# A change to a kernel

A Trainium2 kernel in raw Bass. Each change is traced through the code before it is run; then its result is given, and at the end why.

## The inputs

From the reference program:

~~~python
D_MODEL = 2048
BATCH = 1
SEQ = 256
DEPTH = 1
CHUNK = 64
D_MIX = D_MODEL
HG_WIDTH = D_MIX // 2
HG_EXPAND = 128
HG_HEADS = HG_WIDTH // HG_EXPAND
HG_DK = HG_EXPAND
HG_DV = HG_WIDTH // HG_HEADS
MLA_WIDTH = D_MIX - HG_WIDTH
V_DIM = 128
MLA_HEADS = MLA_WIDTH // V_DIM
QK_NOPE = 128
QK_ROPE = 64
QK_DIM = QK_NOPE + QK_ROPE
Q_LORA = 512
KV_LORA = 512
ROPE_THETA = 10000.0
Q_BLOCK = 128
ATTN_SCALE = QK_DIM ** -0.5
D_FF = ((8 * D_MODEL // 3 + 255) // 256) * 256
NORM_EPS = 1e-6
IN_SIZES = (HG_WIDTH, HG_WIDTH, HG_WIDTH, HG_WIDTH, Q_LORA, KV_LORA, QK_ROPE)
D_IN = sum(IN_SIZES)
IN_SPLITS = tuple(int(v) for v in np.cumsum(IN_SIZES)[:-1])
kernel_name = "hymba_style_hgrn2_mla_swiglu"
_drawn_inputs = setup_inputs
def setup_inputs(seed: int = 0) -> dict:
    key = jax.random.key(seed)
    ks = jax.random.split(key, 17)
    f32 = jnp.float32
    def nrm(k, shape, fan_in):
        return jax.random.normal(k, shape, f32) * (fan_in ** -0.5)
    def gain(k, shape):
        return 1.0 + 0.02 * jax.random.normal(k, shape, f32)
    x = jax.random.normal(ks[0], (BATCH, SEQ, D_MODEL), f32)
    offset = jax.random.randint(ks[1], (BATCH, 1), 0, 4096, dtype=jnp.int32)
    positions = offset + jnp.arange(SEQ, dtype=jnp.int32)[None, :]
    return {
        "x": x,
        "positions": positions,
        "attn_norm_w": gain(ks[2], (DEPTH, D_MODEL)),
        "w_in": nrm(ks[3], (DEPTH, D_MODEL, D_IN), D_MODEL),
        "hgrn_lb": 0.5 * jax.random.normal(ks[4], (DEPTH + 1, HG_HEADS * HG_DK), f32),
        "hgrn_norm_w": gain(ks[5], (DEPTH, HG_DV)),
        "mla_q_norm_w": gain(ks[6], (DEPTH, Q_LORA)),
        "w_uq": nrm(ks[7], (DEPTH, Q_LORA, MLA_HEADS * QK_DIM), Q_LORA),
        "mla_kv_norm_w": gain(ks[8], (DEPTH, KV_LORA)),
        "w_ukv": nrm(ks[9], (DEPTH, KV_LORA, MLA_HEADS * (QK_NOPE + V_DIM)), KV_LORA),
        "q_head_norm_w": gain(ks[10], (DEPTH, QK_DIM)),
        "k_head_norm_w": gain(ks[11], (DEPTH, QK_DIM)),
        "w_out": nrm(ks[12], (DEPTH, D_MIX, D_MODEL), D_MIX),
        "ffn_norm_w": gain(ks[13], (DEPTH, D_MODEL)),
        "w_gate_up": nrm(ks[14], (DEPTH, D_MODEL, 2 * D_FF), D_MODEL),
        "w_down": nrm(ks[15], (DEPTH, D_FF, D_MODEL), D_FF),
    }
def setup_inputs(seed=0):
    import zlib
    import numpy as np
    out = dict(_drawn_inputs(seed))
    spreads = {}
    factors = {'attn_norm_w': 4.244,
     'hgrn_norm_w': 5.691,
     'mla_q_norm_w': 8.0,
     'mla_kv_norm_w': 8.0,
     'q_head_norm_w': 8.0,
     'k_head_norm_w': 8.0,
     'ffn_norm_w': 11.998}
    for name, (base, spread) in spreads.items():
        noise = np.random.default_rng([zlib.crc32(name.encode()), seed]).standard_normal(out[name].shape)
        drawn = base * np.exp(spread * noise) if base else spread * noise
        out[name] = __import__('jax').numpy.asarray(drawn.astype(out[name].dtype))
    for name, factor in factors.items():
        out[name] = (out[name] * factor).astype(out[name].dtype)
    return out
~~~

## The kernel

This version passes the check below. Parts that the changes do not touch are left out, as marked.

~~~python
from contextlib import ExitStack
import numpy as np
import concourse.bass as bass
from concourse import mybir
F32 = mybir.dt.float32
F32R = mybir.dt.float32r
I32 = mybir.dt.int32
ALU = mybir.AluOpType
ACT = mybir.ActivationFunctionType
AX = mybir.AxisListType
P = 128
D = 2048
SEQ = 256
NT = SEQ // P
CHUNK = 64
KT = D // P
HG = 1024
GH = 4
GW = GH * P
LORA = 512
HEADS = 8
NOPE, ROPE = 128, 64
QK = NOPE + ROPE
HALF = ROPE // 2
D_FF = 5632
NB = 512
EPS = 1e-6
SCALE = float(QK) ** -0.5
MASKED = -1e30
LEVELS = 6
RING = 4
LEAD = 3
GRAN = 1024
SIDE = 4
LAT_COLS = (384, 384, 320)
LAT_PIECES = ((0, 0, 384, 0, 0), (1, 0, 128, 0, 384), (1, 128, 256, 1, 0), (2, 0, 256, 1, 256), (2, 256, ROPE, 2, 0))
V_ATTN, V_FFN, V_QN, V_KVN, V_HG, V_ROWS = 0, KT, 2 * KT, 2 * KT + 4, 2 * KT + 8, 2 * KT + 9
def main_blocks():
    def rows(n, first=0):
        return [first + P * k for k in range(n)]
    w, at = [], 4 * HG
    for n, cols in enumerate(LAT_COLS):
        w.append(("lat", n, "w_in", at, cols, rows(KT), 2))
        at += cols
    w.append(("hq", 0, "w_in", 0, GW, rows(KT), 2))
    w.append(("hf", 0, "w_in", HG, GW, rows(KT), 2))
    heavy = [("hi", 0, 2 * HG), ("hg", 0, 3 * HG), ("hq", 1, GW), ("hf", 1, HG + GW)]
    for j in range(HEADS // 2):
        w.append(("uq", j, "w_uq", 2 * QK * j, 2 * QK, rows(LORA // P), 2))
        w.append(("ukv", j, "w_ukv", NB * j, NB, rows(LORA // P), 2))
        kind, g, c0 = heavy[j]
        w.append((kind, g, "w_in", c0, GW, rows(KT), 2))
    w.append(("hi", 1, "w_in", 2 * HG + GW, GW, rows(KT), 2))
    w.append(("hg", 1, "w_in", 3 * HG + GW, GW, rows(KT), 2))
    w += [("out1", c, "w_out", NB * c, NB, rows(8, HG) + rows(4), 2) for c in range(4)]
    w += [("out2", c, "w_out", NB * c, NB, rows(4, GW), 2) for c in range(4)]
    return w
BLOCKS = main_blocks()
GRANULES = [(b, k, blk[6]) for b, blk in enumerate(BLOCKS) for k in range(0, len(blk[5]), blk[6])]
G0 = len(GRANULES)
END = {blk[:2]: 1 + max(g for g, x in enumerate(GRANULES) if x[0] == b) for b, blk in enumerate(BLOCKS)}
BLOCK_OF = {blk[:2]: b for b, blk in enumerate(BLOCKS)}
NFF = D_FF // NB
GU = 2 * KT // 2
DOWN_KT = D_FF // P
DN = DOWN_KT // 2
G1 = G0 + NFF * GU
def schedule():
    s = [(-LEAD, ("vec", 0))] + [(j - LEAD, ("x", j)) for j in range(8)]
    s += [(5, ("r1a",)), (6, ("r1b",)), (7, ("vec", 1))]
    s += [(END[("lat", n)], ("lat_in", n)) for n in range(3)]
    for i in range(2):
        e = END[("lat", i + 1)]
        s += [(e + 1, ("lat_a", i)), (e + 2, ("lat_b", i)), (e + 4, ("lat_t", i, 0)), (e + 4, ("lat_t", i, 1))]
    s += [(10, ("angles",)), (11, ("sines",)), (13, ("lb_a", 0)), (14, ("lb_b", 0))]
    s += [(e + 1, ("kr_a",)), (e + 3, ("kr_b",))]
    for j in range(HEADS // 2):
        e = END[("uq", j)]
        s += [(e, ("q_a", j)), (e + 1, ("q_b", j)), (e + 3, ("q_t", j))]
        e = END[("ukv", j)]
        s += [(e, ("k_a", j)), (e + 1, ("k_b", j)), (e + 3, ("k_t", j))]
        for h in (2 * j, 2 * j + 1):
            p = e + 5 + 3 * (h % 2)
            s += [(p, ("scores", h)), (p + 1, ("softmax", h)), (p + 3, ("probs_t", h)), (p + 5, ("attend", h))]
    for g in range(2):
        e = END[("hf", g)]
        s += [(END[("hq", g)], ("hq", g)), (e, ("hf_a", g)), (e + 1, ("hf_b", g))]
        s += [(e + 2, ("turn", g, 0, t)) for t in range(NT)]
        s += [(e + 3, ("turn", g, n, t)) for n in (1, 2) for t in range(NT)]
        p = e + 5
        s += [(p, ("pairs", g, 0))]
        for l in range(1, LEVELS + 1):
            s += [(p, ("lev_a", g, l)), (p + 1, ("lev_b", g, l)), (p + 3, ("pairs", g, l))]
            p += 3 - (g and l % 2)
        s += [(p + 1, ("join_a", g)), (p + 2, ("join_b", g)), (p + 4, ("join7", g)), (p + 5, ("join_c", g)),
              (p + 7, ("join8", g))]
        if not g:
            s += [(p + 9, ("lb_a", 1)), (p + 10, ("lb_b", 1))]
        s += [(END[("hi", g)], ("hi", g)), (END[("hg", g)], ("hg", g))]
        p = max(p + 9, END[("hg", g)] + 2)
        s += [(p, ("o_a", g)), (p + 1, ("o_b", g))]
        p = max(p + 4, END[("ukv", HEADS // 2 - 1)])
        s += [(p, ("o_t", g, 0)), (p, ("o_t", g, 1))]
    for c in range(4):
        s += [(END[("out1", c)], ("out1", c))]
        e = END[("out2", c)]
        s += [(e, ("out2", c)), (e + 2, ("x2", c, 0)), (e + 2, ("x2", c, 1))]
    e = END[("out2", 3)]
    s += [(e + 3, ("r2a",)), (e + 4, ("r2b",))]
    return sorted(s, key=lambda x: x[0])
SCHEDULE = schedule()
MT = [(k + 8) % 12 for k in range(12)]
def loads(g):
    return g // RING + 1
def steps_at(position):
    return [step for p, step in SCHEDULE if p == position]
def side_uses(step):
    kind = step[0]
    if kind in ("x", "x2", "lat_t", "o_t"):
        return [(step, "dve")]
    if kind in ("vec", "turn", "probs_t", "join7", "join8"):
        return [(step, "act")]
    if kind in ("q_t", "k_t"):
        return [(step + (0,), "act"), (step + (1,), "act")]
    if kind in ("pairs", "o_a"):
        return [(step + (t,), "dve") for t in range(NT)]
    if kind in ("scores", "attend"):
        return [(step, "dve")]
    return []
USES = [u for _, step in SCHEDULE for u in side_uses(step)]
USE = {key: n for n, (key, _) in enumerate(USES)}
GIVEN, _given = {}, {"act": 0, "dve": 0}
for _, _step in SCHEDULE:
    if _step[0] != "o_a":
        for _key, _engine in side_uses(("o_a", _step[1]) if _step[0] == "o_b" else _step):
            _given[_engine] += 1
            GIVEN[USE[_key]] = _given[_engine]
SPLITS = [step for _, step in SCHEDULE if step[0] in ("x", "x2", "lat_t", "o_t", "attend")]
SPLIT = {step: n for n, step in enumerate(SPLITS)}
RMS = [step for _, step in SCHEDULE if step[0] in ("r1a", "lat_a", "q_a", "k_a", "o_a", "r2a")]
def squares_of(step):
    return {"r1a": 8, "lat_a": 2, "kr_a": 2, "q_a": 4, "k_a": 4, "o_a": NT * GH, "out2": NT}.get(step[0], 0)
SQUARES = {}
for _, _step in SCHEDULE:
    SQUARES[_step] = sum(squares_of(s) for s in SQUARES) + squares_of(_step)
def split_needed(g):
    b, k, n = GRANULES[g]
    kind, i = BLOCKS[b][:2]
    if (kind, i) == ("lat", 0):
        return SPLIT[("x", k // 2)] + 1
    if kind == "uq":
        return SPLIT[("lat_t", 0, 1)] + 1
    if kind == "ukv":
        return SPLIT[("lat_t", 1, 1)] + 1
    if kind == "out1":
        return max(SPLIT[("attend", HEADS - 1)], SPLIT[("o_t", 0, 1)]) + 1
    if kind == "out2":
        return SPLIT[("o_t", 1, 1)] + 1
    return SPLIT[("x", 7)] + 1
def hybrid_layer(nc, x, positions, attn_norm_w, w_in, hgrn_lb, hgrn_norm_w, mla_q_norm_w, w_uq, mla_kv_norm_w,
                 w_ukv, q_head_norm_w, k_head_norm_w, w_out, ffn_norm_w, w_gate_up, w_down, out):
    weights = {"w_in": w_in[0], "w_uq": w_uq[0], "w_ukv": w_ukv[0], "w_out": w_out[0]}
    w_gu = w_gate_up[0]
    w_dn = w_down[0]
    x_v = x[0].rearrange("(t p) d -> p t d", p=P)
    out_v = out[0].rearrange("(t p) d -> p t d", p=P)
    with ExitStack() as ctx:
        def sb(name, shape, dt=F32, where=ctx):
            return where.enter_context(nc.sbuf_tensor(name, shape, dt))
        def sem(name):
            return ctx.enter_context(nc.semaphore(name))
        raw = sb("raw", [P, RING, GRAN])
        w_hi = sb("w_hi", [P, RING, GRAN], F32R)
        w_lo = sb("w_lo", [P, RING, GRAN], F32R)
        hT_hi = sb("hT_hi", [P, KT, SEQ], F32R)
        hT_lo = sb("hT_lo", [P, KT, SEQ], F32R)
        X = sb("X", [P, NT, D])
        ident = sb("ident", [P, P])
        vec_cols = sb("vec_cols", [P, V_ROWS])
        junk = sb("junk", [P, QK])
        stat = sb("stat", [P, 72])
        r_in = stat[:, 0:2]
        r_ffn = stat[:, 2:4]
        sumsq = stat[:, 4:12]
        std = stat[:, 12:20]
        inv = stat[:, 20:28]
        sumsq_kr = stat[:, 28:30]
# ... lines 188 to 195 left out
        def mb(name, shape, dt=F32):
            return sb(name, shape, dt, mix)
        mT_hi = mb("mT_hi", [P, 12, SEQ], F32R)
        mT_lo = mb("mT_lo", [P, 12, SEQ], F32R)
        lat = mb("lat", [P, NT, LORA])
        stage = mb("stage", [P, 2, NT, 2, QK])
        stage_r = mb("stage_r", [P, 2, NT, 2, ROPE])
        rot = mb("rot", [P, 4, NT, 2, HALF])
        qTr = mb("qTr", [P, HEADS // 2, SEQ])
        kTr = mb("kTr", [P, HEADS // 2, SEQ])
        val = mb("val", [P, NT, HEADS, P])
# ... lines 207 to 223 left out
        hq = lat
# ... lines 225 to 231 left out
        E = mb("E", [P, 2, GH * SEQ])
# ... lines 233 to 245 left out
        main = [[ctx.enter_context(nc.psum_tensor(f"main{p}{t}", [P, NB], F32)) for t in range(NT)] for p in range(2)]
        side = [ctx.enter_context(nc.psum_tensor(f"side{n}", [P, NB], F32)) for n in range(SIDE)]
# ... lines 248 to 263 left out
        s_dchain = sem("s_dchain")
        s_lat = sem("s_lat")
        s_sq = sem("s_sq")
        s_mean = sem("s_mean")
        s_std = sem("s_std")
        s_inv = sem("s_inv")
# ... lines 270 to 289 left out
        FF = len(BLOCKS)
        DOWN = FF + 2 * NFF
        PG, PU = FF % 2, (FF + 1) % 2
        def taken(b):
            return NT * (b // 2 + 1)
        def bank(n):
            return side[n % SIDE]
        N_SMALL = 7
        N_IDENT = 2
        N_CONST = 2 + 3 + 1 + 3 * LEVELS + 1 + 2 + HALF
        @block.sync
        def _(sp):
            def slot_free(g):
                sp.wait_ge(s_hi, g - RING + 1)
                sp.wait_ge(s_lo, g - RING + 1)
            def load_x(c):
                sp.dma_start(X[:, :, c * NB:(c + 1) * NB], x_v[:, :, c * NB:(c + 1) * NB]).then_inc(s_x[c], 16)
            sp.dma_start(vec_rows[0:KT, :], attn_norm_w.rearrange("a (k p) -> (a k) p", p=P)).then_inc(s_attn, 16)
            load_x(0)
            for g, (b, k, n) in enumerate(GRANULES):
# ... lines 310 to 313 left out
                dst = raw[:, g % RING, 0:n * cols].rearrange("p (k c) -> p k c", k=n)
                sp.dma_start(dst, src).then_inc(s_raw[g % RING], 16)
                if g < 3:
                    load_x(g + 1)
# ... lines 318 to 340 left out
        def _(pool):
            made = [0]
            def done(ins):
                made[0] += 1
                ins.then_inc(s_const, 1)
            def settle():
                pool.wait_ge(s_const, made[0])
            done(pool.memset(ident[:, :], 0.0))
            settle()
            done(pool.affine_select(out=ident[:, :], in_=ident[:, :], compare_op=ALU.not_equal, fill=1.0, base=0,
                                    pattern=[[-1, P]], channel_multiplier=1))
            pool.dma_start(lb[:, :, :], hgrn_lb[:, 0:GW].partition_broadcast(P)).then_inc(s_lbin, 16)
            done(pool.memset(mask_add[:, :], 0.0))
            settle()
# ... lines 355 to 381 left out
            pool.wait_ge(s_side, USE[("join8", 0)] + 1)
            pool.dma_start(lb[:, :, :], hgrn_lb[:, GW:2 * GW].partition_broadcast(P)).then_inc(s_lbin, 16)
            pool.wait_ge(s_side, USE[("scores", HEADS - 1)] + 1)
            pool.dma_start(X[:, :, :], x_v).then_inc(s_xagain, 16)
        @block.scalar
        def _(act):
            activation = nc.scalar.activation
            copy = nc.scalar.copy
            def convert(slot, load, g, n=GRAN):
                act.wait_ge(s_raw[slot], 16 * load)
                if not isinstance(g, int) or g >= RING:
                    act.wait_ge(s_used, g - RING + 1)
                copy(w_hi[:, slot, 0:n], raw[:, slot, 0:n]).then_inc(s_hi, 1)
            def block_banks(kind, i):
                act.wait_ge(s_used, END[(kind, i)])
                b = BLOCK_OF[(kind, i)]
                return main[b % 2], s_taken[b % 2]
            def filled(key):
                act.wait_ge(s_side, USE[key] + 1)
                return bank(USE[key])
            n_squares = [0]
            def square(src, total, **kw):
                if n_squares[0]:
                    act.wait_ge(s_sq, n_squares[0])
                n_squares[0] += 1
                n = src.shape[-1]
                activation((junk if n <= QK else wide_junk)[:, 0:n], src, ACT.Square, accum_out=total, **kw).then_inc(s_sq, 1)
            def sums_free(step):
                if RMS.index(step):
                    act.wait_ge(s_mean, RMS.index(step))
            def root(step, n):
                i = RMS.index(step)
                act.wait_ge(s_mean, i + 1)
                activation(guess[:, 0:n], std[:, 0:n], ACT.Ln).then_inc(s_std, 1)
                act.wait_ge(s_std, 2 * i + 1)
                activation(guess[:, 0:n], guess[:, 0:n], ACT.Exp, scale=-0.5).then_inc(s_std, 1)
            def table(name="natural_log_exp_and_others"):
                nc.scalar.preload_act_table_set(name)
            def split_hi(parts):
                for dst, src, col in parts:
                    if col is None:
                        ins = copy(dst, src)
                    else:
                        ins = activation(dst, src, ACT.Copy, scale=vec_cols[:, col:col + 1])
                ins.then_inc(s_thi, 1)
            def small_loads():
                rows = ((V_FFN, ffn_norm_w), (V_QN, mla_q_norm_w), (V_KVN, mla_kv_norm_w), (V_HG, hgrn_norm_w))
                for r, w in rows:
                    v = w.rearrange("a (k p) -> (a k) p", p=P)
                    act.dma_start(more_rows[r - KT:r - KT + v.shape[0], :], v).then_inc(s_small, 16)
                act.dma_start(pos_i[:, :], positions[0].rearrange("(t p) -> p t", p=P),
                              allow_slow_non_contiguous=True).then_inc(s_small, 16)
                act.dma_start(qw_row[:, :], q_head_norm_w[0].partition_broadcast(P)).then_inc(s_small, 16)
                act.dma_start(kw_row[:, :], k_head_norm_w[0].partition_broadcast(P)).then_inc(s_small, 16)
            def step(s):
                kind, a = s[0], s[1:]
                if kind == "vec":
                    lo, hi = ((0, KT), (KT, V_ROWS))[a[0]]
                    copy(vec_cols[:, lo:hi], filled(s)[:, 0:hi - lo]).then_inc(s_given["act"], 1)
                    act.wait_ge(s_given["act"], GIVEN[USE[s]])
                elif kind == "x":
# ... lines 443 to 497 left out
                elif kind == "softmax":
                    h, b = a[0], a[0] % 2
                    act.wait_ge(s_top, h + 1)
                    for t, (lo, hi) in enumerate(((0, P), (P, 3 * P))):
                        activation(probs[:, b, lo:hi], probs[:, b, lo:hi], ACT.Exp, scale=SCALE,
                                   bias=shift[:, 2 * b + t:2 * b + t + 1],
                                   accum_out=total_p[:, 2 * b + t:2 * b + t + 1]).then_inc(s_exp, 1)
                elif kind == "probs_t":
                    copy(probsT[:, a[0] % 2, :], filled(s)[:, 0:3 * P]).then_inc(s_given["act"], 1)
                elif kind == "attend":
                    split_hi([(mT_hi[:, MT[a[0]], :], filled(s)[:, 0:SEQ], None)])
                elif kind in ("hq", "hf_a", "hi", "hg"):
                    ps, read = block_banks(kind[:2], a[0])
                    dst, fn = {"hq": (hq, ACT.Silu), "hf_a": (hlf, ACT.Sigmoid), "hi": (hv, ACT.Copy),
                               "hg": (hgate, ACT.Silu)}[kind]
                    if kind == "hq" and not a[0]:
                        act.wait_ge(s_side, USE[("lat_t", 0, 1)] + 1)
                    if a[0] and kind == "hg":
                        act.wait_ge(s_given["dve"], GIVEN[USE[("o_a", 0, NT - 1)]])
                    for t in range(NT):
                        activation(dst[:, t, :], ps[t][:, :], fn, scale=r_in[:, t:t + 1]).then_inc(read, 1)
                    table("natural_log" if kind == "hf_a" else "natural_log_exp_and_others")
                elif kind == "hf_b":
                    act.wait_ge(s_f, a[0] + 1)
                    activation(hlf[:, :, :], hlf[:, :, :], ACT.Ln).then_inc(s_logf, 1)
                    table()
                elif kind == "turn":
                    g, n, t = a
                    if g:
# ... lines 527 to 532 left out
                    v = E[:, l % 2, :].rearrange("p (n two h) -> p n two h", two=2, h=1 << (l - 1))
                    activation(v[:, :, 0, :], v[:, :, 0, :], ACT.Exp, scale=-1.0)
                    activation(v[:, :, 1, :], v[:, :, 1, :], ACT.Exp).then_inc(s_dec, 1)
                elif kind == "join_b":
                    act.wait_ge(s_arg, (LEVELS + 1) * (a[0] + 1))
                    activation(E[:, 0, :], E[:, 0, :], ACT.Exp, scale=-1.0)
                    activation(E[:, 1, :], hbT[:, :, :].rearrange("p h t -> p (h t)"), ACT.Exp)
                    ends = hbT[:, :, :].rearrange("p h (c t) -> p h c t", t=CHUNK)[:, :, :, CHUNK - 1]
                    activation(chunk_decay[:, :, :], ends, ACT.Exp).then_inc(s_dec, 1)
                elif kind == "join7":
                    src = filled(s)[0:CHUNK, :].rearrange("p (h t c) -> p h t c", h=GH, t=2)
                    copy(hS[0:CHUNK, :, 0:2, CHUNK:P], src).then_inc(s_given["act"], 1)
                elif kind == "join8":
                    copy(hS[:, :, 2, :], filled(s)[:, :].rearrange("p (h t) -> p h t", h=GH))\
                        .then_inc(s_given["act"], 1)
                elif kind == "o_a":
                    sums_free(s)
                    for t in range(NT):
                        ps = filled(s + (t,))
                        for h in range(GH):
                            square(ps[:, h * P:(h + 1) * P], sumsq[:, GH * t + h:GH * t + h + 1])
                elif kind == "o_b":
                    root(("o_a",) + a, NT * GH)
                elif kind == "o_t":
                    g, j = a
                    dst, k = (hT_hi, 12 + 2 * j) if g else (mT_hi, MT[HEADS + 2 * j])
                    split_hi([(dst[:, k:k + 2, :], filled(s)[:, :].rearrange("p (k t) -> p k t", k=2), V_HG)])
                elif kind == "out2":
                    c = a[0]
                    b = BLOCK_OF[s]
                    act.wait_ge(s_taken[b % 2], taken(b))
                    for t in range(NT):
                        square(X[:, t, c * NB:(c + 1) * NB], sumsq_x[:, 4 * t + c:4 * t + c + 1])
                elif kind == "x2":
                    ps, k = filled(s), 4 * a[0] + 2 * a[1]
                    split_hi([(hT_hi[:, k + n, :], ps[:, n * SEQ:(n + 1) * SEQ], V_FFN + k + n) for n in range(2)])
                elif kind == "r2b":
                    root(("r2a",), NT)
            def silu(i):
                act.wait_ge(s_used, G0 + KT // 2 + GU * i)
                for t in range(NT):
                    activation(gate[:, t, :], main[PG][t][:, :], ACT.Silu, scale=r_ffn[:, t:t + 1])\
                        .then_inc(s_taken[PG], 1)
            def split_hidden(i):
                for u in range(2):
                    act.wait_ge(s_turned, 2 * i + u + 1)
                    copy(aT_hi[:, bass.ds(4 * i + 2 * u, 2), :],
                         side[u][:, :].rearrange("p (k t) -> p k t", k=2)).then_inc(s_ahi, 1)
            table("natural_log_exp_and_others")
            for g in range(-LEAD, G0):
                n = g + LEAD
                convert(n % RING, loads(n), n, granule_size(n))
                for s in steps_at(g):
                    step(s)
            for j in range(GU):
                n = G0 + j + LEAD
                convert(n % RING, loads(n), n)
                for s in steps_at(G0 + j):
                    step(s)
                if j == KT // 2:
                    act.wait_ge(s_inv, len(RMS))
                    silu(0)
            with act.Fori(1, NFF) as i:
                for j in range(GU):
                    n = G0 + j + LEAD
                    convert(n % RING, loads(n) + (GU // RING) * i, n + GU * i)
                    if j == 3:
                        split_hidden(i - 1)
                    if j == KT // 2:
                        act.wait_ge(s_taken[PU], taken(FF + 1) + NT * (i - 1))
                        silu(i)
# ... lines 604 to 607 left out
        def _(dve):
            tt, ts, stt = nc.vector.tensor_tensor, nc.vector.tensor_scalar, nc.vector.scalar_tensor_tensor
            chain = [0]
            def link(ins):
                chain[0] += 1
                ins.then_inc(s_dchain, 1)
                dve.wait_ge(s_dchain, chain[0])
            def convert(slot, g, n=GRAN):
                dve.wait_ge(s_hi, g + 1)
                tt(w_lo[:, slot, 0:n], raw[:, slot, 0:n], w_hi[:, slot, 0:n].bitcast(F32), ALU.subtract)\
                    .then_inc(s_lo, 1)
            def block_banks(kind, i):
                dve.wait_ge(s_used, END[(kind, i)])
                b = BLOCK_OF[(kind, i)]
                return main[b % 2], s_taken[b % 2]
            def filled(key):
                dve.wait_ge(s_side, USE[key] + 1)
                return bank(USE[key])
            def split_lo(s, parts):
                dve.wait_ge(s_thi, SPLIT[s] + 1)
                for dst, src, hi, col in parts:
                    if col is None:
                        ins = tt(dst, src, hi.bitcast(F32), ALU.subtract)
                    else:
                        ins = stt(out=dst, in0=src, scalar=vec_cols[:, col:col + 1], in1=hi.bitcast(F32),
                                  op0=ALU.mult, op1=ALU.subtract)
                ins.then_inc(s_tlo, 1)
                dve.wait_ge(s_tlo, SPLIT[s] + 1)
                dve.sem_inc(s_given["dve"], 1)
            def mean(n, width):
                ts(std[:, 0:n], std[:, 0:n], 1.0 / width, EPS, ALU.mult, ALU.add).then_inc(s_mean, 1)
            def sums(s):
                dve.wait_ge(s_sq, SQUARES[s])
            def reciprocal(s, dst, n):
                dve.wait_ge(s_std, 2 * (RMS.index(s) + 1))
                y, e = guess[:, 0:n], polish[:, 0:n]
                link(tt(e, y, y, ALU.mult))
                link(tt(e, e, std[:, 0:n], ALU.mult))
                link(ts(e, e, -0.5, 1.5, ALU.mult, ALU.add))
                tt(dst, y, e, ALU.mult).then_inc(s_inv, 1)
                dve.wait_ge(s_inv, RMS.index(s) + 1)
            def rotate(dst, src):
                n = src.shape[2]
                a, b = src[:, :, :, 0:HALF], src[:, :, :, HALF:ROPE]
                sin = sincos[:, 0, :, :].unsqueeze(2).to_broadcast([P, NT, n, HALF])
                cos = sincos[:, 1, :, :].unsqueeze(2).to_broadcast([P, NT, n, HALF])
                r = [rot[:, m, :, 0:n, :] for m in range(4)]
                tt(r[0], a, cos, ALU.mult)
                tt(r[1], b, sin, ALU.mult)
                tt(r[2], a, sin, ALU.mult)
                link(tt(r[3], b, cos, ALU.mult))
                tt(dst[:, :, :, 0:HALF], r[0], r[1], ALU.subtract)
                return tt(dst[:, :, :, HALF:ROPE], r[2], r[3], ALU.add)
            def angles():
                dve.wait_ge(s_small, 16 * N_SMALL)
                dve.wait_ge(s_const, N_CONST)
                link(nc.vector.tensor_copy(pos_f[:, :], pos_i[:, :]))
                for t in range(NT):
                    for f in range(2):
                        ins = ts(sincos[:, f, t, :], freq[:, :], pos_f[:, t:t + 1], None, ALU.mult)
                link(ins)
                to_int = 1.5 * 2.0 ** 23
                far = 4096.0
                for f, quarter in ((0, 0.0), (1, 0.25)):
                    ins = ts(turns[:, f, :, :], sincos[:, f, :, :], 1.0 / (2.0 * np.pi), quarter, ALU.mult, ALU.add)
                link(ins)
                link(ts(turns[:, :, :, :], turns[:, :, :, :], to_int, to_int, ALU.add, ALU.subtract))
                link(ts(turns_hi[:, :, :, :], turns[:, :, :, :], 1.0 / far, to_int, ALU.mult, ALU.add))
                link(ts(turns_hi[:, :, :, :], turns_hi[:, :, :, :], to_int, far, ALU.subtract, ALU.mult))
                link(tt(turns[:, :, :, :], turns[:, :, :, :], turns_hi[:, :, :, :], ALU.subtract))
                two_pi = 2.0 * np.pi
                c1 = np.floor(two_pi * 2 ** 9) / 2 ** 9
                c2 = np.floor((two_pi - c1) * 2 ** 21) / 2 ** 21
                c3 = two_pi - c1 - c2
                for c in (c1, c2, c3):
                    for n in (turns_hi, turns):
                        flat = [v[:, :, :, :].rearrange("p f t h -> p (f t h)") for v in (sincos, n)]
                        link(stt(out=flat[0], in0=flat[1], scalar=-float(c), in1=flat[0], op0=ALU.mult, op1=ALU.add))
                link(ts(sincos[:, 1, :, :], sincos[:, 1, :, :], float(np.pi / 2), None, ALU.add))
                pi = 3.1415925
                ts(sincos[:, :, :, :], sincos[:, :, :, :], pi, -pi, ALU.min, ALU.max).then_inc(s_angle, 1)
            def step(s):
                kind, a = s[0], s[1:]
                if kind == "x":
                    ps, k = filled(s), 2 * a[0]
                    split_lo(s, [(hT_lo[:, k + n, :], ps[:, n * SEQ:(n + 1) * SEQ], hT_hi[:, k + n, :],
                                  V_ATTN + k + n) for n in range(2)])
                elif kind in ("r1a", "r2a"):
                    src = sumsq if kind == "r1a" else sumsq_x
                    sums(s)
                    link(nc.vector.tensor_reduce(std[:, 0:NT], src[:, :].rearrange("p (t c) -> p t c", t=NT), AX.X,
                                                 ALU.add))
                    mean(NT, D)
                elif kind == "r1b":
                    reciprocal(("r1a",), r_in[:, :], NT)
                elif kind == "r2b":
                    reciprocal(("r2a",), r_ffn[:, :], NT)
                elif kind == "angles":
                    angles()
                elif kind == "lat_a":
                    sums(s)
                    ts(std[:, 0:NT], sumsq[:, 0:NT], 1.0 / LORA, EPS, ALU.mult, ALU.add).then_inc(s_mean, 1)
                elif kind == "lat_in":
                    ps, read = block_banks("lat", a[0])
# ... lines 712 to 717 left out
                elif kind == "lat_b":
                    reciprocal(("lat_a",) + a, inv[:, 0:NT], NT)
                    for t in range(NT):
                        v = latents[a[0]][:, t, :]
                        ts(v, v, inv[:, t:t + 1], None, ALU.mult).then_inc(s_lat, 1)
                elif kind == "lat_t":
                    i, j = a
# ... lines 725 to 739 left out
                elif kind == "lb_b":
                    dve.wait_ge(s_lbexp, a[0] + 1)
                    link(tt(lb_tmp[:, :], lb[:, 0, :], lb[:, 1, :], ALU.add))
                    link(nc.vector.reciprocal(lb_tmp[:, :], lb_tmp[:, :]))
                    link(tt(lb[:, 0, :], lb[:, 0, :], lb_tmp[:, :], ALU.mult))
                    link(ts(lb[:, 1, :], lb[:, 0, :], -1.0, 1.0, ALU.mult, ALU.add))
                    link(ts(lb[:, 0, :], lb[:, 0, :], 1e-19, None, ALU.max))
                elif kind == "q_a":
                    sums(s)
                    ts(std[:, 0:4], sumsq[:, 0:4], 1.0 / QK, EPS, ALU.mult, ALU.add).then_inc(s_mean, 1)
                elif kind == "k_a":
                    sums(s)
                    link(tt(std[:, 0:4].rearrange("p (t h) -> p t h", t=NT),
                            sumsq[:, 0:4].rearrange("p (t h) -> p t h", t=NT),
                            sumsq_kr[:, :].unsqueeze(2).to_broadcast([P, NT, 2]), ALU.add))
                    mean(4, QK)
                elif kind in ("q_b", "k_b"):
                    j, b = a[0], int(kind == "k_b")
                    ps, read = block_banks("uq" if kind == "q_b" else "ukv", j)
                    reciprocal((kind[0] + "_a",) + a, inv[:, 0:4], 4)
                    if j:
                        dve.wait_ge(s_side, USE[(kind[0] + "_t", j - 1, 1)] + 1)
                    if kind == "q_b":
                        for t in range(NT):
                            for h in range(2):
                                ins = stt(out=stage[:, b, t, h, :], in0=ps[t][:, h * QK:(h + 1) * QK],
                                          scalar=inv[:, 2 * t + h:2 * t + h + 1], in1=qw_row[:, :],
                                          op0=ALU.mult, op1=ALU.mult)
                            ins.then_inc(read, 1)
                        dve.wait_ge(read, taken(BLOCK_OF[("uq", j)]))
                        rotate(stage_r[:, b, :, :, :], stage[:, b, :, :, NOPE:QK]).then_inc(s_stage, 1)
                    else:
                        dve.wait_ge(s_val, NT * (j + 1))
                        for t in range(NT):
                            for h in range(2):
                                at = h * (NOPE + P)
                                ins = stt(out=stage[:, b, t, h, 0:NOPE], in0=ps[t][:, at:at + NOPE],
                                          scalar=inv[:, 2 * t + h:2 * t + h + 1], in1=kw_row[:, 0:NOPE],
                                          op0=ALU.mult, op1=ALU.mult)
                            ins.then_inc(read, 1)
                        for t in range(NT):
                            for h in range(2):
                                ins = ts(stage_r[:, b, t, h, :], kr[:, t, :], inv[:, 2 * t + h:2 * t + h + 1], None,
                                         ALU.mult)
                        ins.then_inc(s_stage, 1)
                elif kind == "scores":
                    h, b = a[0], a[0] % 2
                    ps = filled(s)
                    if h >= 2:
                        dve.wait_ge(s_side, USE[("probs_t", h - 2)] + 1)
                    for t, (lo, hi) in enumerate(((0, P), (P, 3 * P))):
                        ins = nc.vector.tensor_tensor_reduce(
                            out=probs[:, b, lo:hi], in0=ps[:, lo:hi], in1=mask_add[:, 2 * P - (hi - lo):2 * P], scale=1.0,
                            scalar=-3.0e38, op0=ALU.add, op1=ALU.max, accum_out=top[:, 2 * b + t:2 * b + t + 1])
                    ins.then_inc(s_given["dve"], 1)
                    dve.wait_ge(s_given["dve"], GIVEN[USE[s]])
                    ts(shift[:, 2 * b:2 * b + 2], top[:, 2 * b:2 * b + 2], -SCALE, None, ALU.mult).then_inc(s_top, 1)
                elif kind == "softmax":
                    h, b = a[0], a[0] % 2
                    dve.wait_ge(s_exp, NT * (h + 1))
                    link(nc.vector.reciprocal(inv_p[:, 2 * b:2 * b + 2], total_p[:, 2 * b:2 * b + 2]))
                    for t, (lo, hi) in enumerate(((0, P), (P, 3 * P))):
                        ins = ts(probs[:, b, lo:hi], probs[:, b, lo:hi], inv_p[:, 2 * b + t:2 * b + t + 1], None,
                                 ALU.mult)
                    ins.then_inc(s_prob, 1)
                elif kind == "attend":
                    k = 4 + a[0]
                    split_lo(s, [(mT_lo[:, MT[a[0]], :], filled(s)[:, 0:SEQ], mT_hi[:, MT[a[0]], :], None)])
                elif kind == "hf_a":
                    g = a[0]
                    b = BLOCK_OF[("hf", g)]
                    dve.wait_ge(s_taken[b % 2], taken(b))
                    if g:
                        dve.wait_ge(s_side, USE[("turn", 0, 1, NT - 1)] + 1)
                    wide = [lb[:, n, :].unsqueeze(1).to_broadcast([P, NT, GW]) for n in range(2)]
                    link(tt(hlf[:, :, :], hlf[:, :, :], wide[1], ALU.mult))
                    tt(hlf[:, :, :], hlf[:, :, :], wide[0], ALU.add).then_inc(s_lbused, 1)
                    dve.wait_ge(s_lbused, g + 1)
                    ts(hk[:, :, :], hlf[:, :, :], -1.0, 1.0, ALU.mult, ALU.add).then_inc(s_f, 1)
                elif kind == "lev_a":
                    g, l = a
                    dve.wait_ge(s_given["act"], GIVEN[USE[("turn", g, 2, NT - 1)]])
                    if l > 2:
                        dve.wait_ge(s_side, USE[("pairs", g, l - 2, NT - 1)] + 1)
                    elif g:
                        dve.wait_ge(s_side, USE[("o_t", g - 1, 1)] + 1)
                    h = 1 << (l - 1)
                    n = GH * SEQ // (2 * h)
                    b_ = hbT[:, :, :].rearrange("p a t -> p (a t)").rearrange("p (n w) -> p n w", w=2 * h)
                    mid = b_[:, :, h - 1:h].to_broadcast([P, n, 2 * h])
                    tt(E[:, l % 2, :].rearrange("p (n w) -> p n w", w=2 * h), b_, mid, ALU.subtract)\
                        .then_inc(s_arg, 1)
                elif kind == "lev_b":
                    g, l = a
# ... lines 834 to 839 left out
                elif kind == "pairs":
                    g, l = a
                    mask = (ident[:, :] if l == 0 else masks[:, l - 1, :]).bitcast(I32)
                    for t in range(NT):
                        ps = filled(s + (t,))
# ... lines 845 to 870 left out
                elif kind == "o_a":
                    sums(s)
                    ts(std[:, 0:NT * GH], sumsq[:, 0:NT * GH], 1.0 / P, EPS, ALU.mult, ALU.add).then_inc(s_mean, 1)
                elif kind == "o_b":
                    g = a[0]
# ... lines 876 to 891 left out
                elif kind in ("out1", "out2"):
# ... lines 893 to 899 left out
                    for t in range(NT):
                        v = X[:, t, c * NB:(c + 1) * NB]
                        tt(v, v, ps[t][:, :], ALU.add).then_inc(read, 1)
                elif kind == "x2":
                    ps, k = filled(s), 4 * a[0] + 2 * a[1]
                    split_lo(s, [(hT_lo[:, k + n, :], ps[:, n * SEQ:(n + 1) * SEQ], hT_hi[:, k + n, :],
                                  V_FFN + k + n) for n in range(2)])
            def multiply_gate(i):
                dve.wait_ge(s_used, G0 + GU + GU * i)
                dve.wait_ge(s_taken[PG], taken(FF) + NT * i)
                for t in range(NT):
                    stt(out=hidden[:, t, :], in0=main[PU][t][:, :], scalar=r_ffn[:, t:t + 1], in1=gate[:, t, :],
                        op0=ALU.mult, op1=ALU.mult).then_inc(s_taken[PU], 1)
            def split_hidden(i):
                for u in range(2):
                    dve.wait_ge(s_ahi, 2 * i + u + 1)
                    at = bass.ds(4 * i + 2 * u, 2)
                    tt(aT_lo[:, at, :], side[u][:, :].rearrange("p (k t) -> p k t", k=2),
                       aT_hi[:, at, :].bitcast(F32), ALU.subtract).then_inc(s_alo, 1)
            def add_down(d):
                b = DOWN + d
                dve.wait_ge(s_used, G1 + DN * (d + 1))
                for t in range(NT):
                    v = X[:, t, d * NB:(d + 1) * NB]
                    tt(v, v, main[b % 2][t][:, :], ALU.add).then_inc(s_taken[b % 2], 1)
            for g in range(-LEAD, G0):
                n = g + LEAD
# ... lines 927 to 952 left out
        def _(pe):
# ... lines 954 to 968 left out
            def use(key):
                n = USE[key]
                if n >= SIDE:
                    pe.wait_ge(s_given[USES[n - SIDE][1]], GIVEN[n - SIDE])
                return bank(n)
            def given(key):
                pe.wait_ge(s_given["act"], GIVEN[USE[key]])
            def turn_x(s, k, where=X):
                ps = use(s)
                for n in range(2):
                    for t in range(NT):
                        at = n * SEQ + t * P
                        m = transpose(ps[:, at:at + P], where[:, t, (k + n) * P:(k + n + 1) * P], ident[:, :])
                m.then_inc(s_side, 1)
            def step(s):
                kind, a = s[0], s[1:]
                if kind == "vec":
# ... lines 986 to 1046 left out
                elif kind == "turn":
# ... lines 1048 to 1051 left out
                    else:
                        pe.wait_ge(s_f if n == 1 else s_logf, g + 1)
                    ps = use(s)
                    for h in range(GH):
# ... lines 1056 to 1107 left out
                elif kind == "o_t":
                    g, j = a
                    pe.wait_ge(s_given["dve"], GIVEN[USE[("o_a", g, NT - 1)]])
                    turn_x(s, 2 * j, E[:, 0, :].rearrange("p (t c) -> p t c", t=NT))
            def lhs_of(kind, ks):
                if kind == "ukv":
                    return mT_hi, mT_lo, [4 + k for k in ks]
                if kind == "out1":
                    return mT_hi, mT_lo, [MT[k] for k in ks]
                if kind == "out2":
                    return hT_hi, hT_lo, [12 + k for k in ks]
                return (mT_hi, mT_lo, ks) if kind == "uq" else (hT_hi, hT_lo, ks)
# ... lines 1120 to 1131 left out
            def turn_hidden(i):
                pe.wait_ge(s_taken[PU], taken(FF + 1) + NT * i)
                for u in range(2):
                    for n in range(2):
                        for t in range(NT):
                            at = n * SEQ + t * P
                            m = transpose(side[u][:, at:at + P], hidden[:, t, (2 * u + n) * P:(2 * u + n + 1) * P],
                                          ident[:, :])
                    m.then_inc(s_turned, 1)
            def gate_and_up(i, first=False):
                for j in range(GU):
                    g = G0 + j
                    if first:
                        for s in steps_at(g):
                            step(s)
                        pe.wait_ge(s_tlo, SPLIT[("x2",) + divmod(min(j, 7), 2)] + 1)
                    elif j == 3:
                        turn_hidden(i - 1)
# ... lines 1150 to 1168 left out
def granule_size(g):
    if g >= G0:
        return GRAN
    b, _, n = GRANULES[g]
    return n * BLOCKS[b][4]
_INS = ["x", "positions", "attn_norm_w", "w_in", "hgrn_lb", "hgrn_norm_w", "mla_q_norm_w", "w_uq", "mla_kv_norm_w",
        "w_ukv", "q_head_norm_w", "k_head_norm_w", "w_out", "ffn_norm_w", "w_gate_up", "w_down"]
def kernel(**inputs):
# ... lines 1177 to 1180 left out
    for name in _INS:
        a = np.ascontiguousarray(inputs[name])
        arrays[f"in_{name}"] = a
        args.append(nc.dram_tensor(f"in_{name}", a.shape, mybir.dt.from_np(a.dtype), kind="ExternalInput").ap())
    args.append(nc.dram_tensor("out_0", (1, SEQ, D), F32, kind="ExternalOutput").ap())
# ... lines 1186 to 1189 left out
~~~

## The check

Each version is built for the chip and then run in the instruction-level simulator with its race detector on. The run must end, and the outputs must be finite and agree with the reference within bounds. A version can fail by a data race, a semaphore race, a deadlock, NaN or inf, wrong values, a read of memory that it has not written, or a refusal by the build. The simulator fills memory that was never written with NaN and refuses most reads of bytes that still belong to an earlier tile.

## Change 1, to the kernel above

~~~diff
--- before.py
+++ after.py
@@ -35,6 +35,7 @@
 LAT_COLS = (384, 384, 320)
 LAT_PIECES = ((0, 0, 384, 0, 0), (1, 0, 128, 0, 384), (1, 128, 256, 1, 0), (2, 0, 256, 1, 256), (2, 256, ROPE, 2, 0))
 V_ATTN, V_FFN, V_QN, V_KVN, V_HG, V_ROWS = 0, KT, 2 * KT, 2 * KT + 4, 2 * KT + 8, 2 * KT + 9
+ORDER = "hq0 uq0 hf0 ukv0 hi0 uq1 hg0 ukv1 hq1 uq2 ukv2 hf1 uq3 ukv3 hi1 hg1"
 def main_blocks():
     def rows(n, first=0):
         return [first + P * k for k in range(n)]
@@ -42,16 +43,15 @@
     for n, cols in enumerate(LAT_COLS):
         w.append(("lat", n, "w_in", at, cols, rows(KT), 2))
         at += cols
-    w.append(("hq", 0, "w_in", 0, GW, rows(KT), 2))
-    w.append(("hf", 0, "w_in", HG, GW, rows(KT), 2))
-    heavy = [("hi", 0, 2 * HG), ("hg", 0, 3 * HG), ("hq", 1, GW), ("hf", 1, HG + GW)]
-    for j in range(HEADS // 2):
-        w.append(("uq", j, "w_uq", 2 * QK * j, 2 * QK, rows(LORA // P), 2))
-        w.append(("ukv", j, "w_ukv", NB * j, NB, rows(LORA // P), 2))
-        kind, g, c0 = heavy[j]
-        w.append((kind, g, "w_in", c0, GW, rows(KT), 2))
-    w.append(("hi", 1, "w_in", 2 * HG + GW, GW, rows(KT), 2))
-    w.append(("hg", 1, "w_in", 3 * HG + GW, GW, rows(KT), 2))
+    first = {"hq": 0, "hf": HG, "hi": 2 * HG, "hg": 3 * HG}
+    for name in ORDER.split():
+        kind, n = name[:-1], int(name[-1])
+        if kind == "uq":
+            w.append((kind, n, "w_uq", 2 * QK * n, 2 * QK, rows(LORA // P), 2))
+        elif kind == "ukv":
+            w.append((kind, n, "w_ukv", NB * n, NB, rows(LORA // P), 2))
+        else:
+            w.append((kind, n, "w_in", first[kind] + GW * n, GW, rows(KT), 2))
     w += [("out1", c, "w_out", NB * c, NB, rows(8, HG) + rows(4), 2) for c in range(4)]
     w += [("out2", c, "w_out", NB * c, NB, rows(4, GW), 2) for c in range(4)]
     return w
@@ -72,7 +72,7 @@
     for i in range(2):
         e = END[("lat", i + 1)]
         s += [(e + 1, ("lat_a", i)), (e + 2, ("lat_b", i)), (e + 4, ("lat_t", i, 0)), (e + 4, ("lat_t", i, 1))]
-    s += [(10, ("angles",)), (11, ("sines",)), (13, ("lb_a", 0)), (14, ("lb_b", 0))]
+    s += [(10, ("angles",)), (11, ("sines",)), (e + 10, ("lb_a", 0)), (e + 12, ("lb_b", 0))]
     s += [(e + 1, ("kr_a",)), (e + 3, ("kr_b",))]
     for j in range(HEADS // 2):
         e = END[("uq", j)]
@@ -84,10 +84,9 @@
             s += [(p, ("scores", h)), (p + 1, ("softmax", h)), (p + 3, ("probs_t", h)), (p + 5, ("attend", h))]
     for g in range(2):
         e = END[("hf", g)]
-        s += [(END[("hq", g)], ("hq", g)), (e, ("hf_a", g)), (e + 1, ("hf_b", g))]
-        s += [(e + 2, ("turn", g, 0, t)) for t in range(NT)]
-        s += [(e + 3, ("turn", g, n, t)) for n in (1, 2) for t in range(NT)]
-        p = e + 5
+        s += [(END[("hq", g)], ("hq", g)), (e, ("hf_a", g)), (e + 2, ("hf_b", g))]
+        s += [(e + 2 + n, ("turn", g, n, t)) for n in range(3) for t in range(NT)]
+        p = e + 6
         s += [(p, ("pairs", g, 0))]
         for l in range(1, LEVELS + 1):
             s += [(p, ("lev_a", g, l)), (p + 1, ("lev_b", g, l)), (p + 3, ("pairs", g, l))]
@@ -95,16 +94,15 @@
         s += [(p + 1, ("join_a", g)), (p + 2, ("join_b", g)), (p + 4, ("join7", g)), (p + 5, ("join_c", g)),
               (p + 7, ("join8", g))]
         if not g:
-            s += [(p + 9, ("lb_a", 1)), (p + 10, ("lb_b", 1))]
+            s += [(p + 11, ("lb_a", 1)), (p + 13, ("lb_b", 1))]
         s += [(END[("hi", g)], ("hi", g)), (END[("hg", g)], ("hg", g))]
         p = max(p + 9, END[("hg", g)] + 2)
         s += [(p, ("o_a", g)), (p + 1, ("o_b", g))]
         p = max(p + 4, END[("ukv", HEADS // 2 - 1)])
         s += [(p, ("o_t", g, 0)), (p, ("o_t", g, 1))]
     for c in range(4):
-        s += [(END[("out1", c)], ("out1", c))]
-        e = END[("out2", c)]
-        s += [(e, ("out2", c)), (e + 2, ("x2", c, 0)), (e + 2, ("x2", c, 1))]
+        s += [(END[("out1", c)], ("out1", c)), (END[("out2", c)], ("out2", c)), (END[("out2", c)] + 1, ("sq2", c))]
+    s += [(END[("out2", c)] + 2, ("x2", c, n)) for c in range(4) for n in range(2)]
     e = END[("out2", 3)]
     s += [(e + 3, ("r2a",)), (e + 4, ("r2b",))]
     return sorted(s, key=lambda x: x[0])
@@ -139,7 +137,7 @@
 SPLIT = {step: n for n, step in enumerate(SPLITS)}
 RMS = [step for _, step in SCHEDULE if step[0] in ("r1a", "lat_a", "q_a", "k_a", "o_a", "r2a")]
 def squares_of(step):
-    return {"r1a": 8, "lat_a": 2, "kr_a": 2, "q_a": 4, "k_a": 4, "o_a": NT * GH, "out2": NT}.get(step[0], 0)
+    return {"r1a": 8, "lat_a": 2, "kr_a": 2, "q_a": 4, "k_a": 4, "o_a": NT * GH, "sq2": NT}.get(step[0], 0)
 SQUARES = {}
 for _, _step in SCHEDULE:
     SQUARES[_step] = sum(squares_of(s) for s in SQUARES) + squares_of(_step)
@@ -557,9 +555,9 @@
                     g, j = a
                     dst, k = (hT_hi, 12 + 2 * j) if g else (mT_hi, MT[HEADS + 2 * j])
                     split_hi([(dst[:, k:k + 2, :], filled(s)[:, :].rearrange("p (k t) -> p k t", k=2), V_HG)])
-                elif kind == "out2":
+                elif kind == "sq2":
                     c = a[0]
-                    b = BLOCK_OF[s]
+                    b = BLOCK_OF[("out2", c)]
                     act.wait_ge(s_taken[b % 2], taken(b))
                     for t in range(NT):
                         square(X[:, t, c * NB:(c + 1) * NB], sumsq_x[:, 4 * t + c:4 * t + c + 1])
@@ -803,7 +801,6 @@
                                  ALU.mult)
                     ins.then_inc(s_prob, 1)
                 elif kind == "attend":
-                    k = 4 + a[0]
                     split_lo(s, [(mT_lo[:, MT[a[0]], :], filled(s)[:, 0:SEQ], mT_hi[:, MT[a[0]], :], None)])
                 elif kind == "hf_a":
                     g = a[0]
~~~

### Trace

1. Hunks in order.
- `ORDER` and `main_blocks`: block order after the three `lat` blocks changes; touches `END`, `BLOCK_OF`, parity `main[b % 2]`, `s_taken`.
- `lb_a`/`lb_b` 0 move to e+10, e+12; touches `lb`, `s_lbexp`.
- `hf_b` to e+2, `turn` n at e+2+n, `pairs` from e+6; touches `s_logf`, `s_f`, `s_side`, side banks.
- `lb_a`/`lb_b` 1 move to p+11, p+13.
- New step `sq2` at END+1; `x2` listed apart; touches `X`, `sumsq_x`, `s_sq`.
- `squares_of` renames `out2` to `sq2`; ScalarE branch renamed.
- Unused `k` removed from `attend`.

2. New ends. `lat` blocks have 8 granules: 8, 16, 24. Heavy blocks take 8, `uq`/`ukv` take 2. hq0 32, uq0 34, hf0 42, ukv0 44, hi0 52, uq1 54, hg0 62, ukv1 64, hq1 72, uq2 74, ukv2 76, hf1 84, uq3 86, ukv3 88, hi1 96, hg1 104. out1: 110, 116, 122, 128; out2: 130 to 136. Old ends: hq0 32, hf0 40, uq0 42, ukv0 44, hi0 52, uq1 54, ukv1 56, hg0 64, uq2 66, ukv2 68, hq1 76, uq3 78, ukv3 80, hf1 88, hi1 96, hg1 104. The block count stays 19 before out1, so `FF`, `PG`, `PU` keep their values. Column offsets match: `first["hq"] + GW`, `HG + GW` and so on.

3. Group 0 timeline, new. e=42: turns 44, 45, 46; pairs0 48; lev_a l at 48, 51, 54, 57, 60, 63; pairs l three later; p=66; join_a 67, join_b 68, join7 70, join_c 71, join8 73; lb_a1 77, lb_b1 79; o_a0 max(75, 64)=75, o_b0 76; o_t0 max(79, 88)=88. Old: p=45+18=63, join8 70, lb 72/73, o_a0 72, o_t0 80.

4. Group 1, new. hf_a 84, hf_b 86, turns 86 to 88, pairs0 and lev_a1 at 90. Old: hf_a 88, turns 90/91, lev_a1 93. Does lev_a(1,1) still follow o_t0? `dve.wait_ge(s_side, USE[("o_t", g - 1, 1)] + 1)`; o_t0 is at 88, before 90, so the wait can be met and `E` is protected. Steps 2,3,2,3,2,3 give p=105, join8 112, o_a1 114, o_t1 118, ahead of the first out2 granule at 128.

5. Is `lb` ready in time? lb_b0 at 24+12=36 comes before hf_a0 at 42 on VectorE, and each line is `link`ed. lb_b1 at 79 comes before hf_a1 at 84. GpSimd reloads `lb` after `USE[("join8", 0)] + 1`, at 73, before lb_a1 at 77; join8 descends from hf_a0's reads through `s_f`. The ScalarE `lb_b` branch is left out. Neither move shows a fault.

6. hq1 moves from 76 to 72. It writes `hq`, which is `lat`. The only guard printed is `if kind == "hq" and not a[0]`, so for g=1 just `s_used >= 72` applies. Who reads `hq` last in group 0? The TensorE `turn` n=0 at 44 is the candidate; its body is left out. If that is the last read, `s_used` 72 comes from later matmuls, and the Trainium skill, "PSUM — Partial Sum Buffer", states that matmuls start and complete in program order, so the write follows. In the old order hq1 came after join8(0) (76 against 70); now it precedes join8(0) at 73 and follows join_c at 71. Whether join steps read `hq` is in left-out lines. This stays open.

7. hi1 at 96 and hg1 at 104 are unchanged. hg1 waits on `GIVEN[USE[("o_a", 0, NT - 1)]]`, given at o_b0 76, earlier. hf_a1 overwrites `hlf` on ScalarE after `s_used` 84; its last readers are turns at 46 on TensorE, completed earlier in matmul order.

8. RMS pairs share `sumsq`, `std`, `guess`, `inv`. Do any interleave? New (a, b): lat1 25/26, q0 34/35, k0 44/45, q1 54/55, k1 64/65, q2 74/75, o0 75/76, k2 76/77, q3 86/87, k3 88/89, o1 114/115. The run 74 to 77 is tight. `sorted` is stable, and attention steps are listed before HGRN steps.
Position 75: q_b2, then o_a0. Position 76: k_a2, then o_b0. So k_a2 falls between o_a0 and o_b0. RMS order: r1a 0, lat 1, 2, q0 3, k0 4, q1 5, k1 6, q2 7, o_a0 8, k_a2 9. In the old order o_a0 72/73 stood alone (k2 68/69, q3 78/79).

9. Follow it on VectorE. o_a0 at 75: `ts(std[:, 0:NT * GH], sumsq...).then_inc(s_mean, 1)` writes `std[:, 0:8]`, making `s_mean` 9. k_a2 at 76: `sums(s)` waits for the squares of k_a2, then `link(tt(std[:, 0:4]...` and `mean(4, QK)` overwrite `std[:, 0:4]`, raising `s_mean` to 10. The o_a0 means in columns 0 to 3 are gone before o_b0's root.

10. Follow it on ScalarE. k_a2's branch is left out; `sums_free` there would wait `s_mean >= 9`, met by o_a0, so no deadlock. Then o_b0: `root(("o_a",) + a, NT * GH)` waits `s_mean >= 9`, already met, and reads `std[:, 0:8]` with Ln. VectorE writes `std[:, 0:4]` once the last k_a2 square increments `s_sq`. ScalarE issues Ln right after that square. Nothing orders this read against the VectorE write: both hang only on the squares. That is a read and a write of the same SBUF bytes, unordered on every schedule.

11. Is a semaphore fault met first? `s_mean >= 9` is a wait that ScalarE already passed in `sums_free`, on the o_a0 increment, so it is not ambiguous; the increment to 10 merely lands later. `s_std` counts stay in order: o_b0's root gives 17, 18, k_b2's gives 19, 20, matching indices 8 and 9. Even without the detector the values would be wrong, since `reciprocal` for o_a0 multiplies by the overwritten `std`.

12. Earlier positions. q_t0 at 37 precedes k_t0 47; scores0 at 49. q_b j waits q_t j-1, always earlier. uq0 granules 32, 33 need lat_t(0,1) at 20; ukv0 needs 28. Attend for heads 0 to 7: 54, 57, 74, 77, 86, 89, 98, 101. MT[h]=(h+8)%12: heads 0 to 3 use slots 8 to 11; heads 4, 5 write slots 0, 1 at 86, 89, the `uq` operand, whose last granules 84, 85 come before in TensorE order. o_t0 writes slots 4 to 7 at 88, after ukv3. Side uses near 75: o_a0 holds two banks until 76; k_a2 uses none. hf_b at 44 and turn n=2 at 46 are ordered by `s_logf`. No earlier fault shows.

13. `sq2`: waits `taken(b)` of out2 c, at 131 to 137, before r2a at 139; `SQUARES` follows the schedule. x2 stays at END+2 with unchanged relative order. VectorE keeps its `out2` branch.

14. Ranking. The unordered access to `std[:, 0:4]` at position 76 is certain from printed lines. The hq1 question at 72 is only possible and would also be a data race. Wrong values would follow only if the detector let the run finish. The forecast is a data race between o_b0's Ln on ScalarE and k_a2's write on VectorE.

Verdict before the run: it fails with a data race (chance of passing: 3 in 100).

### Result

The version failed with a data race.

~~~text
RaceCondition: Single-core race (core 0)
WRITE(stat) without proper synchronization with prior op READ(stat) which is Activation instruction #239, but this WRITE is only synchronized with Activation instructions through #238.
Prior Instruction I-1660 : ACT Activation wait:S[s_mean]>=9 out=[dt.float32@stat_set+54:[[72, 128], [1, 8]]] in=[dt.float32@stat_set+12:[[72, 128], [1, 8]], 0, 1, 0] func=ActivationFunctionType.Ln  update:S[s_std]++1
Current Instruction I-3142 : DVE TensorTensor wait:S[s_sq]>=46 out=[dt.float32@stat_set+12:[[72, 128], [1, 4]]] in=[dt.float32@stat_set+4:[[72, 128], [1, 4]], dt.float32@stat_set+28:[[72, 128], [1, 2], [0, 2]]] op=AluOpType.add  update:S[s_dchain]++1
~~~

## Trying a fix

Steps 8 to 10 found it: I-1660 is o_b0's Ln after `s_mean` 9, reading eight columns from `stat` 12; I-3142 is k_a2's add on VectorE, after `s_sq` 46, rewriting four. The o_a/o_b pair must follow k_b2; no other printed pair interleaves.

~~~diff
--- before.py
+++ after.py
@@ -97,5 +97,5 @@
             s += [(p + 11, ("lb_a", 1)), (p + 13, ("lb_b", 1))]
         s += [(END[("hi", g)], ("hi", g)), (END[("hg", g)], ("hg", g))]
-        p = max(p + 9, END[("hg", g)] + 2)
+        p = max(p + 11 - 2 * g, END[("hg", g)] + 2)
         s += [(p, ("o_a", g)), (p + 1, ("o_b", g))]
         p = max(p + 4, END[("ukv", HEADS // 2 - 1)])
~~~

Group 0 moves to o_a0 77, listed after k_b2, and o_b0 78; the next pair starts at 86. VectorE's k_b2 has then waited on `s_std` before `std` is rewritten. Group 1 stays at 114 and `o_t` 0 at 88. No side use falls between o_a0 and o_b0, so banks free themselves. The open risks are the early hq1 write at 72 and left-out readers; these keep the forecast short of certain. Chance of passing: 79 in 100.

The patched version passed the check.

The run confirms that the race is gone and that no other fault surfaced in the simulator; the patched version was not run on a chip. The patch cures the fault. It gives up two positions of earliness for `o_a` 0 and `o_b` 0. "The o_a/o_b pair must follow k_b2" is too strong: the two halves only have to stay together outside every other pair. The new offset is tied to this `ORDER`.

## Why change 1 failed

The rule comes from the code. The RMS steps share `std`, and only schedule order keeps one pair's halves together: each printed b step's `reciprocal` waits on `s_std` for both `root` activations before VectorE reaches the next a step. Before the change that order protected these lines, because `k_a` 2 and `k_b` 2 stood at 68/69 and `o_a` 0 and `o_b` 0 at 72/73.

A chip would be harmed too (not run). The Trainium skill, "Trainium Architecture — The Big Picture", states that engines synchronise only through semaphores, so the Ln can read `k_a` 2's values.

The trace in hindsight. Step 8 decided it, and step 10 named the pair in the message.

Step 9 is false in "gone before o_b0's root". The read and the write are unordered, as step 10 says, and the message lists the Ln as the prior access.

Step 10 assumed the left-out ScalarE `k_a` branch; `s_sq>=46` and #238/#239 agree with squares that come right before the Ln. Steps 6, 7 and 11 also rested on left-out lines: the `turn` body, `sums_free` in `k_a`, and VectorE's `o_b`.

Step 13's "unchanged relative order" holds only among the `x2` steps. `x2` 0 and `out2` 1 share position 132, and likewise for the next two. The old list put `x2` first there; the new one puts `out2` first. The patched version keeps this new order, and it passed.

The step 6 doubt about `hq` 1 at 72 is settled for the simulator only: the patched version keeps that position.

To carry over. When block order or step offsets change in a position-driven schedule, recompute the position of every two-part step that shares scratch such as `std`, tie order included. Check that no other first half falls between a pair's two halves.
